# A change to a kernel

A Trainium2 kernel in raw Bass. Each change is traced through the code before it is run; then its result is given, and at the end why.

## The inputs

From the reference program:

~~~python
D_MODEL = 2048
BATCH = 1
SEQ = 256
DEPTH = 1
CHUNK = 64
D_MIX = D_MODEL
NORM_EPS = 1e-6
DSA_WIDTH = D_MIX // 2
DSA_HEAD_DIM = 128
DSA_HEADS = DSA_WIDTH // DSA_HEAD_DIM
IDX_HEADS = 16
IDX_DIM = 64
TOPK_MAX = 256
ROPE_THETA = 10000.0
RWKV_WIDTH = D_MIX - DSA_WIDTH
RWKV_HEAD_DIM = 64
RWKV_HEADS = RWKV_WIDTH // RWKV_HEAD_DIM
DECAY_LORA = 64
AICL_LORA = 64
GATE_LORA = 160
GN_EPS = 64e-5
N_GROUPS = 4
EXPERTS_PER_GROUP = 4
N_EXPERTS = N_GROUPS * EXPERTS_PER_GROUP
TOP_K_IN_GROUP = 2
D_EXPERT = 512
DSA_SPLITS = (DSA_WIDTH, DSA_WIDTH, DSA_WIDTH, IDX_HEADS * IDX_DIM, IDX_DIM, IDX_HEADS)
RWKV_SPLITS = (RWKV_WIDTH, DECAY_LORA, RWKV_WIDTH, RWKV_WIDTH, AICL_LORA, GATE_LORA)
DSA_COLS = sum(DSA_SPLITS)
RWKV_COLS = sum(RWKV_SPLITS)
IN_COLS = DSA_COLS + RWKV_COLS
A_HEADS = 8
A_EXPAND = 128
A_HEAD_V = 128
A_WIDTH = A_HEADS * A_EXPAND
A_CHUNK = 16
B_GROUPS = ((128, 1), (512, 4), (2048, 16))
B_HEADS_PER_GROUP = 4
B_HEAD_DIM = 64
C_WIDTH = 768
def setup_inputs(seed=0):
    out = dict(first_inputs(seed))
    for name, value in second_inputs(seed + 1).items():
        if name != "x":
            out[name + "_2"] = value
    return out
def setup_inputs(seed=0):
    import zlib
    import numpy as np
    out = dict(_drawn_inputs(seed))
    spreads = {}
    factors = {'q_gain': 7.277,
     'k_gain': 8.0,
     'k_k': 22.336,
     'k_a': 3.0,
     'ln_x_w': 6.824,
     'ln_x_b': 26.91,
     'b_route_group': 8.0,
     'b_route_expert': 29.315,
     'rel_bias_2': 49.662,
     'mix_norm_pre_2': 5.194,
     'mix_norm_post_2': 86.251,
     'b_gate_2': 37.926,
     'hgrn_norm_w_2': 53.989,
     'conv_b_2': 64.0,
     'conv_ln_g_2': 200.0,
     'conv_ln_b_2': 200.0,
     'mlp_norm_pre_2': 21.656,
     'mlp_norm_post_2': 88.651,
     'g_ffn': 4.797}
    for name, (base, spread) in spreads.items():
        noise = np.random.default_rng([zlib.crc32(name.encode()), seed]).standard_normal(out[name].shape)
        drawn = base * np.exp(spread * noise) if base else spread * noise
        out[name] = __import__('jax').numpy.asarray(drawn.astype(out[name].dtype))
    for name, factor in factors.items():
        out[name] = (out[name] * factor).astype(out[name].dtype)
    return out
~~~

## The kernel

This version passes the check below. Parts that the changes do not touch are left out, as marked.

~~~python
from contextlib import ExitStack
import numpy as np
import concourse.bass as bass
from concourse import mybir
F32 = mybir.dt.float32
F32R = mybir.dt.float32r
U32 = mybir.dt.uint32
ALU = mybir.AluOpType
ACT = mybir.ActivationFunctionType
AX = mybir.AxisListType
P = 128
D = 2048
S = 256
T = S // P
KT = D // P
RING = 8
FEW = 4
KC = 4
KT_HALF = KT // 2
NB = 512
HD, NH = 128, 8
IH, ID = 16, 64
AW = NH * HD
RH, RN = 16, 64
TOPK = 64
QCH = 64
# ... lines 27 to 33 left out
FE = 512
SLICES = 16
GH, GK = 8, 128
GW = GH * GK
BH, BD = 12, 64
# ... lines 39 to 41 left out
CT = CW // P
# ... lines 43 to 76 left out
def rotary(width):
    half = width // 2
    inv = np.float32(10000.0) ** (-np.arange(half, dtype=np.float32) * np.float32(2.0 / width))
    ang = (np.arange(S, dtype=np.float32)[:, None] * inv[None, :]).astype(np.float32)
    both = np.stack([np.cos(ang.astype(np.float64)), np.sin(ang.astype(np.float64))])
# ... lines 82 to 110 left out
class Steps:
    def __init__(self, engine, sem):
        self.engine, self.sem, self.n = engine, sem, 0
# ... lines 114 to 118 left out
class Ring:
    def __init__(self, nc, sem, buf):
        self.buf = buf
        self.full = [sem(f"slot{i}_full") for i in range(RING)]
        self.free = [sem(f"slot{i}_free") for i in range(RING)]
        self.loads, self.uses = [0] * RING, [0] * RING
# ... lines 125 to 127 left out
    def load(self, sp, slot, src, k, cols=NB, view=None, split_out=None):
        if split_out is None:
            sp.wait_ge(self.free[slot], k)
# ... lines 131 to 134 left out
    def first(self, sp, src, slots=RING, begin=0, view=None, split_out=lambda j: None):
# ... lines 136 to 139 left out
    def rest(self, sp, src, iters, body, split, slots=RING, beside=lambda i, j: None, at_last=lambda: None):
        per = body // slots
# ... lines 142 to 148 left out
        for j in range(slots, body):
            ap = src(iters - 1, j)
            self.load(sp, j % slots, ap, None, ap.shape[-1], None, split.out_of_ring(j - slots, iters - 1))
        for n in range(slots):
            self.loads[n] += iters * per - 1
    def done(self, engine, j, i, body, slots=RING):
        engine.wait_ge(self.free[j % slots], i * (body // slots) + (self.uses[j % slots] + j // slots + 2))
    def used(self, iters, body, slots=RING):
        for n in range(slots):
# ... lines 158 to 169 stand in the diff
        tt = slice(t * P, (t + 1) * P)
        return self.a[0][:, k, tt], self.a[1][:, k, tt]
    def begin_scalar(self, sc, cols=lambda j: NB):
        for q in range(4):
            ks = slice(q * KC, (q + 1) * KC)
            self.nc.scalar.copy(self.a[0][:, ks], self.act[:, ks]).then_inc(self.act_hi, 1)
            if q < 2:
                self.hi(sc, q, 0, cols(q))
    def begin_vector(self, ve, cols=lambda j: NB):
        for q in range(4):
            ks = slice(q * KC, (q + 1) * KC)
            ve.wait_ge(self.act_hi, q + 1)
            self.nc.vector.tensor_tensor(self.a[1][:, ks], self.act[:, ks], self.a[0][:, ks].bitcast(F32),
                                         ALU.subtract).then_inc(self.act_lo, 1)
            if q < 2:
                self.lo(ve, q, 0, cols(q))
    def begin_tensor(self, pe):
        pe.sem_inc(self.half_used, 2)
    def part_hi(self, q):
        ks = slice(q * KC, (q + 1) * KC)
        self.nc.scalar.copy(self.a[0][:, ks], self.act[:, ks]).then_inc(self.act_hi, 1)
    def part_lo(self, ve, q):
        ks = slice(q * KC, (q + 1) * KC)
        ve.wait_ge(self.act_hi, q + 1)
        self.nc.vector.tensor_tensor(self.a[1][:, ks], self.act[:, ks], self.a[0][:, ks].bitcast(F32),
                                     ALU.subtract).then_inc(self.act_lo, 1)
    def chunks(self, make, engine, i, first, last, cols=lambda j: NB):
        for j in range(first, last):
            make(engine, j, i, cols(j))
    def _half(self, j, half):
        return (j % 2) * 2 + half
    def _halves(self, j, half, i):
        return i * (2 * self.body) + (2 * j + half + 1)
    def done(self, engine, j, i=0):
        self.ring.done(engine, j, i, self.body, self.slots)
# ... lines 205 to 210 left out
    def hi_half(self, sc, j, half, i, cols=NB):
        ring, slot = self.ring, j % self.slots
        if half == 0:
            sc.wait_ge(ring.full[slot], i * (16 * (self.body // self.slots)) + 16 * (ring.uses[slot] + j // self.slots + 1))
            sc.wait_ge(self.half_used, i * self.body + (j + 1))
        else:
            self.done(sc, j - 2, i)
        ks = slice(half * self.HALF, (half + 1) * self.HALF)
        self.nc.scalar.copy(self.w[0][:, self._half(j, half), :, 0:cols],
                            self.view[:, slot, ks, 0:cols]).then_inc(self.hi_done, 1)
    def hi(self, sc, j, i, cols=NB):
        for half in range(2):
            self.hi_half(sc, j, half, i, cols)
    def lo_half(self, ve, j, half, i, cols=NB):
        ve.wait_ge(self.hi_done, self._halves(j, half, i))
        ks, q = slice(half * self.HALF, (half + 1) * self.HALF), self._half(j, half)
        self.nc.vector.tensor_tensor(self.w[1][:, q, :, 0:cols], self.view[:, j % self.slots, ks, 0:cols],
                                     self.w[0][:, q, :, 0:cols].bitcast(F32), ALU.subtract).then_inc(self.lo_done, 1)
    def lo(self, ve, j, i, cols=NB):
        for half in range(2):
            self.lo_half(ve, j, half, i, cols)
    def use_half(self, pe, j, half, out, parts, k0, first, last, cols=NB, tiles=T, i=0):
        pe.wait_ge(self.lo_done, self._halves(j, half, i))
        for k in range(self.HALF):
            kk = half * self.HALF + k
            w_hi, w_lo = (w[:, self._half(j, half), k, 0:cols] for w in self.w)
            for t in range(tiles):
                a_hi, a_lo = parts(k0 + kk, t)
                passes = [(a_hi, w_hi), (a_hi, w_lo)] + ([] if a_lo is None else [(a_lo, w_hi)])
                for n, (a, w) in enumerate(passes):
                    mm = self.nc.tensor.matmul(out(t), a, w, start=(first and k == n == 0),
                                               stop=(last and k == self.HALF - 1 and n == len(passes) - 1))
        mm.then_inc(self.half_used if half == 0 else self.ring.free[j % self.slots], 1)
    def use(self, pe, j, i, out, parts, k0, first, last, cols=NB, tiles=T):
        if not self.ready:
# ... lines 246 to 251 stand in the diff
    if isinstance(b, int):
        return view[b, c]
    return view[bass.ds(b, 1), c].rearrange("b p k n -> (b p) k n")
def inverse_root(nc, step, x, y, tmp, asked, rooted):
    step.engine.sem_inc(asked, 1)
# ... lines 257 to 265 left out
class Chip:
    def __init__(self, nc, ctx, dram):
        self.nc, self.dram = nc, dram
        self.psum = ctx.enter_context(nc.psum_tensor("psum", [P, 8, 512], F32))
        self.const = ctx.enter_context(nc.sbuf_tensor("const", [P, MAIN], F32))
        self.ring = Ring(nc, lambda n: ctx.enter_context(nc.semaphore(n)),
                         ctx.enter_context(nc.sbuf_tensor("ring", [P, RING, KC, NB], F32)))
        self.cols = ctx.enter_context(nc.sbuf_tensor("cols", [P, P], F32))
        self.warm = ctx.enter_context(nc.sbuf_tensor("warm", [P, 1], F32))
    def c(self, name):
        at, n = COL[name]
        return self.const[:, at:at + n]
    def warm_root(self):
        self.nc.scalar.activation(self.warm[:], self.c("ones")[:, 0:1], ACT.Sqrt)
class Stage:
    def __init__(self, chip, name):
        self.chip, self.name, self.ctx, self.sems = chip, name, ExitStack(), []
# ... lines 283 to 290 left out
    def sb(self, name, shape, dt=F32, align=32):
        return self.ctx.enter_context(self.chip.nc.sbuf_tensor(f"{self.name}_{name}", shape, dt, align_bytes=align))
    def sem(self, name):
        self.sems.append(self.chip.nc.alloc_semaphore(f"{self.name}_{name}"))
        return self.sems[-1]
    def steps(self, engine, name):
        return Steps(engine, self.sem(name))
class RawRows:
    BANKS = 5
    def __init__(self, chip, st, x, squares, sums, zero, split, gain):
        self.chip, self.x, self.squares, self.sums, self.zero, self.split, self.gain = chip, x, squares, sums, zero, split, gain
        self.rows = st.sb("raw_rows", [P, P])
        self.mean, self.rs, self.tmp = (st.sb(f"raw_{n}", [P, T]) for n in ("mean", "rs", "tmp"))
        (self.loaded, self.gain_in, self.rows_in, self.turned, self.copied, self.cleared, self.x_turned, self.summed,
         self.dve, self.asked, self.rooted, self.factored) = (st.sem(f"raw_{n}") for n in (
             "loaded", "gain_in", "rows_in", "turned", "copied", "cleared", "x_turned", "summed", "dve", "asked",
             "rooted", "factored"))
        self.x_in = [st.sem(f"raw_x_in{t}") for t in range(T)]
        self.par = chip.psum[:, 7, 0:NPAR]
        self.early = CC["g_mix"][1]
# ... lines 311 to 321 left out
        for name, (at, n) in CC.items():
# ... lines 323 to 328 left out
    def tensor(self, pe):
        nc, ident = self.chip.nc, self.chip.c("ident")
# ... lines 331 to 337 left out
    def turns(self, pe, first, end):
        nc, ident = self.chip.nc, self.chip.c("ident")
# ... lines 340 to 358 left out
    def part_lo(self, ve, q):
# ... lines 360 to 364 left out
        ins.then_inc(self.split.act_lo, 1)
# ... lines 366 to 371 left out
    def square(self, sc):
        for t in range(T):
            self.chip.nc.scalar.activation(self.squares[:, t], self.x[:, t], ACT.Square,
                                           accum_out=self.sums[:, t]).then_inc(self.summed, 1)
    def root(self):
        root(self.chip.nc, self.mean[:], self.rs[:], self.asked, self.rooted)
    def factors(self, ve):
# ... lines 379 to 383 left out
        ve.sem_inc(self.factored, 1)
CC = {}
_n = 0
for _k, _r in (("g_mix", KT), ("g_ffn", KT), ("mix_norm_pre_2", KT), ("mlp_norm_pre_2", KT), ("c_2", KT),
               ("conv_b_2", CT), ("conv_ln_g_2", CT), ("conv_ln_b_2", CT), ("hgrn_lb_logits_2", GH)):
    CC[_k] = (_n, _r)
    _n += _r
NPAR = _n
class Normed:
    def __init__(self, chip, st, x, y, sums, out, gain, shift=None):
        self.chip, self.x, self.y, self.sums, self.out, self.gain, self.shift = chip, x, y, sums, out, gain, shift
        self.mean, self.rs, self.tmp = (st.sb(f"n_{n}", [P, T]) for n in ("mean", "rs", "tmp"))
        self.dve, self.asked, self.rooted, self.scaled, self.turned, self.left, self.left2 = (
            st.sem(f"n_{n}") for n in ("dve", "asked", "rooted", "scaled", "turned", "left", "left2"))
        self.groups = KT // 2
    def bank(self, g):
        return self.chip.psum[:, 2 + g % 6]
    def root(self):
        root(self.chip.nc, self.mean[:], self.rs[:], self.asked, self.rooted)
    def factors(self, ve):
        nc, step = self.chip.nc, Steps(ve, self.dve)
        step(nc.vector.tensor_reduce(self.mean[:], self.sums, AX.X, ALU.add))
# ... lines 406 to 408 left out
        at = slice(q * NB, (q + 1) * NB)
        for t in range(T):
            ins = self.chip.nc.vector.tensor_scalar(self.y[:, t, at], self.x[:, t, at], self.rs[:, t:t + 1], None, ALU.mult)
            ins.then_inc(self.scaled, 1)
    def tensor(self, pe):
        nc = self.chip.nc
        for g in range(self.groups):
            pe.wait_ge(self.scaled, T * (g // 2 + 1))
            if g >= 6:
                pe.wait_ge((self.left, self.left2)[g % 2], (g - 6) // 2 + 1)
            turn(nc, pe, self.bank(g), self.chip.c("ident"),
                 [self.y[:, t, k * P:(k + 1) * P] for k in (2 * g, 2 * g + 1) for t in range(T)], self.turned)
    def leave_scalar(self, sc, q):
        g = 2 * q
        sc.wait_ge(self.turned, g + 1)
        for k in (2 * g, 2 * g + 1):
            ins = self.chip.nc.scalar.activation(self.out[:, k], self.bank(g)[:, k % 2 * S:(k % 2 + 1) * S], ACT.Identity,
                                                 scale=self.gain[:, k:k + 1],
                                                 bias=0.0 if self.shift is None else self.shift[:, k:k + 1])
        ins.then_inc(self.left, 1)
    def leave_vector(self, ve, q):
# ... lines 430 to 435 left out
        ins.then_inc(self.left2, 1)
    def parts_hi(self, sc, split):
        self.leave_scalar(sc, 0)
        for q in range(KC):
# ... lines 440 to 442 left out
            sc.wait_ge(self.left2, q + 1)
# ... lines 444 to 453 left out
class Modulation:
    def __init__(self, chip, ctx):
        nc = chip.nc
        self.chip, self.used, self.loaded, self.left, self.start = chip, 0, 0, 0, 0
        self.row = ctx.enter_context(nc.sbuf_tensor("ada_row", [P, NB], F32))
        self.copied, self.stored = (ctx.enter_context(nc.semaphore(f"ada_{n}")) for n in ("copied", "stored"))
        at = CC["c_2"][0]
        self.c = lambda k: chip.cols[:, at + k:at + k + 1].broadcast_to([P, 32])
        self.bank = lambda part: chip.psum[:, 7]
# ... lines 463 to 474 left out
        part, half = divmod(group, 2)
# ... lines 476 to 488 left out
        nc, at = self.chip.nc, CC["c_2"][0]
# ... lines 490 to 525 left out
        ring = self.chip.ring
        self.loads, self.uses, self.start = list(ring.loads), list(ring.uses), self.loaded
        self.loaded += RING
    def end(self, upto):
        ring, n = self.chip.ring, (upto - self.start) // RING
        ring.loads, ring.uses = [x + n - 1 for x in self.loads], [x + n for x in self.uses]
# ... lines 532 to 535 left out
    def use(self, pe, n):
        ring, nc = self.chip.ring, self.chip.nc
        for j in range(self.used, self.used + n):
            part, k = divmod(j, KT)
            if k == 0 and part:
                pe.wait_ge(self.copied, part)
            pe.wait_ge(ring.full[j % RING], 16 * (self.uses[j % RING] + (j - self.start) // RING + 1))
            self.product(pe, j, ring.buf[:, j % RING]).then_inc(ring.free[j % RING], 1)
        self.used += n
# ... lines 545 to 550 left out
    def leave(self, sc):
        last = self.left * KT + KT - 1
# ... lines 553 to 565 left out
def rwkv(chip, mixT, x1, vt, bonus, ada):
    nc, d, bank = chip.nc, chip.dram, chip.psum
# ... lines 568 to 575 left out
    half = lambda i: slice(H * i, H * i + H)
    heads = lambda a: a.rearrange("p t (h c) -> p t h c", h=RH)
    with Stage(chip, "rw") as st:
        cur = st.sb("cur", [P, T, CUR])
        sig_w, rate = (st.sb(n, [P, T, AW]) for n in ("sig_w", "rate"))
        kk, gate = (x1[:, t].rearrange("p (t n) -> p t n", t=T) for t in range(T))
# ... lines 582 to 584 left out
        norm, stat, newton = (st.sb(n, [P, T, RH]) for n in ("norm", "stat", "newton"))
# ... lines 586 to 595 left out
        low = pool_[:, 10240:10240 + 4 * S].rearrange("p (j s) -> p j s", j=4)
# ... lines 597 to 623 left out
        at = lambda r0, a, n: d["proj1"][r0:r0 + S, DSA_COLS + a:DSA_COLS + a + n].rearrange("(t p) n -> p t n", p=P)
# ... lines 625 to 824 left out
                        mm = nc.tensor.transpose(bank[0:n, j, t * P:(t + 1) * P], cur[:, t, at_:at_ + n], chip.c("ident"))
# ... lines 826 to 1020 left out
ORDER_OUT = [(0, 0), (0, 1), (1, 0), (1, 1), (0, 2), (0, 3), (1, 2), (1, 3)] + [(b, c) for b in (2, 3) for c in range(KC)]
def mix_output(chip, mixT, x1, vt, bonus, ada, weights, next_weights):
    nc, d, ring, bank = chip.nc, chip.dram, chip.ring, chip.psum
    body, turns_at, spare = len(ORDER_OUT), 3, 8
# ... lines 1025 to 1027 left out
    sq, gate, v = tall(x1[:, 0]), tall(x1[:, 1]), tall(vt[:])
    pair = lambda b: slice((b % 2) * T, (b % 2) * T + T)
    last = lambda b: max(j for j, at in enumerate(ORDER_OUT) if at[0] == b)
# ... lines 1031 to 1033 left out
        split = Split(st, ring, mixT, body, slots=FEW)
        lnr = st.sb("lnr", [P, 2, AW])
        norm, stat, newton = (st.sb(n, [P, T, RH]) for n in ("norm", "stat", "newton"))
        x_in, left, rows_in, dve, centred, squared, asked, rooted, ready, turned, moved = (
            st.sem(n) for n in ("x_in", "left", "rows_in", "dve", "centred", "squared", "asked", "rooted", "ready",
                                "turned", "moved"))
# ... lines 1040 to 1157 left out
SLOTS = AT[3] + CAP[3]
PITCH, ALIGN = 280, 64
BOTH = 3
LOW = (0, SLOTS + CAP[3], SLOTS + CAP[3] + P, SLOTS)
class RouteInputs:
    def __init__(self, chip, st):
        self.d = chip.dram
        self.w, self.b = st.sb("w", [P, KT, NG + NE]), st.sb("b", [P, NG + NE])
        self.masks = st.sb("masks", [P, NCONST - RT0])
        self.w_in, self.b_in, self.masks_in = (st.sem(n) for n in ("w_in", "b_in", "masks_in"))
# ... lines 1168 to 1175 left out
    nc, bank = chip.nc, chip.psum
    with Stage(chip, name) as st:
        mean, scale, tmp = st.sb("mean", [P, T]), st.sb("scale", [P, T]), st.sb("tmp", [P, T])
        summed, dve, asked, rooted, scaled, turned, hi_made, lo_made = (
            st.sem(n) for n in ("summed", "dve", "asked", "rooted", "scaled", "turned", "hi_made", "lo_made"))
# ... lines 1181 to 1223 left out
class Routing:
    def __init__(self, ctx, nc):
        sb = lambda n, s, dt=F32, align=32: ctx.enter_context(nc.sbuf_tensor(f"rt_{n}", s, dt, align_bytes=align))
        self.order = sb("order", [P, NG], mybir.dt.int32)
        self.share, self.slot_share = sb("share", [P, T, EPG]), sb("slot_share", [P, NG, EPG])
        self.parts = [sb(f"a_{n}", [P, KT, S], F32R, ALIGN) for n in ("hi", "lo")]
        self.slot_parts = sb("s", [P, KT, T * PITCH], F32R)
# ... lines 1231 to 1234 left out
        at = group[ROUNDS[s][0]] * EPG + ROUNDS[s][1]
# ... lines 1236 to 1238 left out
    nc, d, bank = chip.nc, chip.dram, chip.psum
# ... lines 1240 to 1242 left out
        w_parts = [st.sb(f"w_{n}", [P, KT, N], F32R) for n in ("hi", "lo")]
# ... lines 1244 to 1252 left out
        ahead, orders = st.sb("ahead", [P, T, NG]), st.sb("orders", [P, NG])
        slots = st.sb("slots", [P, T, SLOTS], F32R)
        exact = slots[:].bitcast(F32)
        y_hi, y_lo = (st.sb(f"y_{n}", [P, T, D], F32R) for n in ("hi", "lo"))
# ... lines 1257 to 1434 left out
N_UP, PAIRED, LAST = 8, 8, len(ROUNDS) - 1
# ... lines 1436 to 1442 left out
    both = "U0 t U1 d0 U2 d1 U3 d2 d3 U4 u0 U5 u1 U6 u2 U7 u3 u4 T u5 D0 u6 D1 u7 D2 D3"
# ... lines 1444 to 1451 left out
CHUNKS, TURNS_AT = chunk_order()
def experts(chip, x1, rt, back, he, sums, ada, mod, modc, squares, source, next_weights):
    nc, ring, bank, d = chip.nc, chip.ring, chip.psum, chip.dram
    n_up, last, body = N_UP, LAST, len(CHUNKS)
    paired = lambda s: PAIRED < s < last
# ... lines 1457 to 1459 left out
    both = lambda s: rank(s) == BOTH
    wide = lambda s: T * rows(s) if both(s) else rows(s)
    half = CAP[BOTH]
    gate_bank, up_bank = (lambda s: 6 if both(s) and paired(s) else 0), (lambda s: 7 if both(s) and paired(s) else 2)
# ... lines 1464 to 1468 left out
    with Stage(chip, "moe") as st:
        split = Split(st, ring, None, body, ready=rt.parts, align=ALIGN)
        heT = [st.sb(f"heT_{n}", [P, KC, S], F32R, ALIGN) for n in ("hi", "lo")]
# ... lines 1472 to 1475 left out
        act_done, he_done, turned, heT_hi, heT_lo, added, placed, returned = (
            st.sem(n) for n in ("act_done", "he_done", "turned", "heT_hi", "heT_lo", "added", "placed", "returned"))
# ... lines 1478 to 1492 left out
        with nc.Block() as block:
# ... lines 1494 to 1503 left out
                def up(s, q, j):
                    to = (gate_bank, up_bank)[q // KC](s)
                    if q == 0 and s > PAIRED + 1 and rank(s) == 0:
                        pe.wait_ge(added, 4 * (s - 2) + 3)
                    if q == 0 and s == PAIRED + 2:
                        pe.wait_ge(returned, 4 * rank(PAIRED - 1))
                    split.use(pe, j, 0, lambda t: bank[0:wide(s), to + t], parts(s),
                              q % KC * KC, q % KC == 0, q % KC == KC - 1, tiles=tiles(s))
# ... lines 1512 to 1526 left out
                def turn_he(s):
                    n = rows(s)
                    if s:
                        pe.wait_ge(added, 4 * s if s > PAIRED else 4 * (s - 1) + tiles(s))
                    pe.wait_ge(he_done, s + 1)
                    for k in range(KC):
                        for t in range(tiles(s)):
                            at = (k % 2 * T + t if rank(s) == 0 else k) * P
                            mm = nc.tensor.transpose(bank[:, 4 + (k // 2 if rank(s) == 0 else 0), at:at + n],
                                                     he[0:n, t, k * P:(k + 1) * P], chip.c("ident")[0:n, 0:n])
                    mm.then_inc(turned, 1)
# ... lines 1538 to 1565 left out
            def _(sc):
                hi = lambda j0, first, end: split.chunks(split.hi, sc, 0, j0 + first, j0 + end)
                def f(s, j):
                    n = rows(s)
                    ring.done(sc, j, 0, body)
                    if both(s):
                        nc.scalar.copy(he[0:half, 1], bank[half:2 * half, gate_bank(s)]).then_inc(below, 1)
                        return
                    nc.scalar.activation(he[0:n, 0:tiles(s)], bank[0:n, 0:tiles(s)], ACT.Silu).then_inc(act_done, 1)
# ... lines 1575 to 1580 left out
                def turned_hi(s):
                    sc.wait_ge(turned, s + 1)
                    if rank(s) == 0:
                        for k in range(2):
                            ins = nc.scalar.copy(heT[0][:, 2 * k:2 * k + 2], flat(k))
                    else:
                        ins = nc.scalar.copy(heT[0][:, :, 0:rows(s)], one_tile[:, :, 0:rows(s)])
                    ins.then_inc(heT_hi, 1)
# ... lines 1589 to 1613 left out
            def _(ve):
                lo = lambda j0, first, end: split.chunks(split.lo, ve, 0, j0 + first, j0 + end)
# ... lines 1616 to 1635 left out
                def turned_lo(s):
                    ve.wait_ge(heT_hi, s + 1)
                    if rank(s) == 0:
                        for k in range(2):
                            ks = slice(2 * k, 2 * k + 2)
                            ins = nc.vector.tensor_tensor(heT[1][:, ks], flat(k), heT[0][:, ks].bitcast(F32), ALU.subtract)
                    else:
                        n = rows(s)
                        lower = heT[0][:, :, n:2 * n] if both(s) else heT[1][:, :, 0:n]
                        ins = nc.vector.tensor_tensor(lower, one_tile[:, :, 0:n], heT[0][:, :, 0:n].bitcast(F32),
                                                      ALU.subtract)
                    ins.then_inc(heT_lo, 1)
# ... lines 1648 to 1701 left out
def feed_forward(chip, act, out, weights, per, x, squares0, gain, shift, part, post):
    nc, ring, bank, d = chip.nc, chip.ring, chip.psum, chip.dram
# ... lines 1704 to 1706 left out
    n_up = 4
    one = n_up + KC
    body, last = one * per, SLICES - 1
# ... lines 1710 to 1719 stand in the diff
        filled, spent, pool, row_made = [st.sem(f"filled{n}") for n in range(2)], st.sem("spent"), st.sem("pool"), st.sem("row_made")
        n_sums = st.sb("n_sums", [P, T, 2])
        norm = Normed(chip, st, x, out, n_sums[:], act, gain, shift)
        r_ss, r_rs, r_nt = (st.sb(n, [P, T]) for n in ("r_ss", "r_rs", "r_nt"))
        r_dve, r_asked, r_rooted, r_summed, n_summed, cleared = (
            st.sem(n) for n in ("r_dve", "r_asked", "r_rooted", "r_summed", "n_summed", "cleared"))
# ... lines 1726 to 1733 stand in the diff
            st.sem(n) for n in ("rows_in", "dve", "squared", "asked", "rooted", "summed", "stored"))
        he_parts = lambda k, t: tuple(x[:, k, t * P:(t + 1) * P] for x in heT)
        final = at(rounds, left, 4, 1)
        def steps(engine, step):
            with engine.Fori(0, rounds) as i:
                for e in range(per):
# ... lines 1740 to 1742 left out
        with nc.Block() as block:
            @block.sync
            def _(sp):
# ... lines 1746 to 1752 left out
                def rows_late():
                    sp.wait_ge(split.act_lo, KT // KC)
                    sp.dma_start(bias, row(d["b_ada_2"][:, at_row])).then_inc(rows_in, 16)
                    sp.dma_start(weight[:], row(d[post])).then_inc(rows_in, 16)
                ring.rest(sp, weights, SLICES // per, body, split, FEW, beside, rows_late)
# ... lines 1758 to 1760 left out
                        sp.wait_ge(summed, 2 * t + n + 1)
                        sp.dma_start(to[t][:, cols], x[:, t, cols]).then_inc(stored, 16)
# ... lines 1763 to 1798 stand in the diff
                mm.then_inc(row_made, 1)
                down(rounds, left, base(left))
            @block.gpsimd
            def _(po):
                step = Steps(po, pool)
                c0 = CC["c_2"][0]
                for k in range(KT):
# ... lines 1806 to 1813 left out
                            step(nc.gpsimd.tensor_tensor(total[:, n], total[:, n], x[:, n], ALU.add))
                    po.sem_inc(spent, 1)
# ... lines 1816 to 1835 stand in the diff
                for n in range(2 * T):
                    t, h = divmod(n, 2)
                    sc.wait_ge(r_summed, n + 1)
                    nc.scalar.activation(out[:, t, half_row(h)], x[:, t, half_row(h)], ACT.Square,
                                         accum_out=n_sums[:, t, h:h + 1]).then_inc(n_summed, 1)
                norm.root()
# ... lines 1842 to 1851 stand in the diff
                        nc.scalar.activation(warm[:], chip.c("ones")[:, 0:1], ACT.Sqrt)
                    sc.wait_ge(added, final + b + 1)
                    for t in range(T):
                        if b:
                            sc.wait_ge(squared, T * (b - 1) + t + 1)
                        nc.scalar.activation(act_[:, t], out[:, t, b * NB:(b + 1) * NB], ACT.Square,
                                             accum_out=squares[:, t, b:b + 1]).then_inc(squared, 1)
                root(nc, ss[:], rs[:], asked, rooted)
# ... lines 1860 to 1875 stand in the diff
                    cols = slice(b * NB, (b + 1) * NB)
                    nc.vector.tensor_tensor(out[:, :, cols], out[:, :, cols], bank[:, pair(b):pair(b) + 2],
# ... lines 1878 to 1890 stand in the diff
                inverse_root(nc, rstep, r_ss[:], r_rs[:], r_nt[:], r_asked, r_rooted)
                for n in range(2 * T):
# ... lines 1893 to 1898 left out
                for q in range(KC):
                    norm.scale(q)
                norm.parts_lo(ve, split, lambda: split.lo_half(ve, 0, 1, 0), lambda: split.lo(ve, 1, 0))
                ve.wait_ge(norm.turned, norm.groups)
                for b in range(4):
                    lo(0, 0, 2 + b, 3 + b)
# ... lines 1905 to 1914 stand in the diff
                    at_b = slice(b * NB, (b + 1) * NB)
                    vstep(nc.vector.tensor_tensor(gate[:, at_b], bank[:, b], bias[:, at_b], ALU.add))
                    vstep(nc.vector.tensor_tensor(gate[:, at_b], gate[:, at_b], weight[:, at_b], ALU.mult))
                for b in range(4):
                    if b < 2:
                        lo(rounds, base(left), 2 + b, 3 + b)
                    if b:
                        done = slice((b - 1) * NB, b * NB)
# ... lines 1923 to 1925 left out
                ve.wait_ge(added, final + 4)
# ... lines 1927 to 1938 left out
        mm = nc.tensor.transpose(bank[:, q * P:(q + 1) * P], x, ident)
# ... lines 1940 to 1942 left out
class Ticks:
    def __init__(self, *parts):
        self.now, self.parts = 0, [[part, next(part)] for part in parts]
# ... lines 1946 to 1951 left out
        while any(due is not None for _, due in self.parts):
            self()
class Rooms:
    def __init__(self, chip, st):
        self.slots = chip.ring.buf[:, FEW:].rearrange("p s k n -> p (s k n)")
        self.work = None
        self.tab, self.most, self.total = st.sb("tab", [BUCKETS + 1, BH]), st.sb("most", [P, 2, 1]), st.sb("total", [P, 2, 1])
# ... lines 1959 to 1964 left out
class BiasRows:
    def __init__(self, chip, st, rooms):
        self.chip = chip
        self.vec = tiled(rooms.flat(0, BH * BVEC), BVEC)
        self.tabw = tiled(rooms.flat(BH * BVEC, BH * P), P)[0:BUCKETS + 1]
        self.hot = tiled(rooms.flat(BH * BVEC + BH * P, len(GROUPS) * BVEC), BVEC)[0:BUCKETS + 1]
        self.tab = rooms.tab
        self.tab_in, self.dve, self.wide, self.made, self.vecs, self.stored = (
            st.sem(n) for n in ("tab_in", "tab_dve", "wide", "bias_made", "vecs", "rows_out"))
# ... lines 1974 to 2003 left out
class Convolution:
    C0, PAD = 4 * GW + 3 * BW, CK - 1
    TAPS = 11
    def __init__(self, chip, st, rooms, yT, start, stored):
        self.chip, self.start, self.stored = chip, start, stored
# ... lines 2009 to 2011 left out
        self.a, self.sq = tiled(rooms.slot(1, 0, T * CW), CW), tiled(rooms.slot(1, 0, CT * S), S)
# ... lines 2013 to 2020 left out
        self.end = start + self.TAPS + 2 * CK
# ... lines 2022 to 2029 left out
        for x, at in ((self.a, self.C0), (self.g, self.C0 + CW)):
            sp.dma_start(x, d["proj2"][:, at:at + CW].rearrange("(t p) n -> p t n", p=P)).then_inc(self.ag_in, 16)
    def tensor(self, pe, bias):
        chip, nc, bank = self.chip, self.chip.nc, self.chip.psum
# ... lines 2034 to 2053 left out
        nc, bank = self.chip.nc, self.chip.psum
# ... lines 2055 to 2069 left out
        nc, bank, acc, step = self.chip.nc, self.chip.psum, self.acc, Steps(ve, self.dve)
# ... lines 2071 to 2077 left out
        n, done = step.n, CT // 2
# ... lines 2079 to 2115 left out
        self.chip, self.yT, self.start, self.stored = chip, yT, start, stored
# ... lines 2117 to 2123 left out
        self.z, self.o, self.sq = self.kh, wide(qh), wide(kh)
        self.at, self.at01 = tiled(rooms.flat(2 * W, GH * T * P), P), tiled(rooms.slot(0, 0, GH * P), P)
# ... lines 2126 to 2139 left out
        self.after = start + self.FIRST + self.EACH * self.LEVELS
# ... lines 2141 to 2163 left out
        nc, bank = self.chip.nc, self.chip.psum
# ... lines 2165 to 2206 left out
        nc, bank, step = self.chip.nc, self.chip.psum, Steps(sc, self.act)
# ... lines 2208 to 2257 left out
        nc, bank, step = self.chip.nc, self.chip.psum, Steps(ve, self.dve)
        at_, n = CC["hgrn_lb_logits_2"]
        logits = self.chip.cols[:, at_:at_ + n]
        e, lb, la, l1, kT, pre, suf, qh, kh, at = (self.e, self.lb, self.la, self.l1, self.kT, self.pre, self.suf, self.qh,
                                                   self.kh, self.at)
# ... lines 2263 to 2488 left out
    def __init__(self, chip, st, rooms, yT, part, post):
        self.chip, self.yT, self.post = chip, yT, post
        self.at = slice(part * D, (part + 1) * D)
        self.merged = yT[:].rearrange("p (t k) s -> p t (k s)", t=T)
        one = T * NB
        self.gate = [[tiled(rooms.slot(0, (3 * n + b) * one, one), NB) for b in range(3)] for n in range(2)]
        self.row, self.bias, self.weight = (rooms.slot(0, at, D) for at in (6 * one, 0, 3 * one))
        self.parts = [st.sb(f"m_{n}", [P, KT, S], F32R, 512) for n in ("hi", "lo")]
        self.junk = st.sb("junk", [P, NB])
        self.gates_in = [st.sem(f"gates_in{n}") for n in range(2)]
        (self.used, self.taken, self.dve, self.turned, self.m_hi, self.m_lo, self.row_in, self.rows_in, self.row_made,
         self.squared, self.left) = (
            st.sem(f"mg_{n}") for n in ("used", "taken", "dve", "turned", "m_hi", "m_lo", "row_in", "rows_in", "row_made",
                                        "squared", "left"))
# ... lines 2503 to 2655 left out
                def square(b):
                    for t in range(T):
                        sc.wait_ge(mg.left, T * b + t + 1)
                        if b or t:
                            sc.wait_ge(mg.squared, T * b + t)
                        nc.scalar.activation(mg.junk[:], bank[:, of_span(b % 3).start + t], ACT.Square,
                                             accum_out=squares[:, t, b:b + 1]).then_inc(mg.squared, 1)
# ... lines 2663 to 3332 left out
~~~

## The check

Each version is built for the chip and then run in the instruction-level simulator with its race detector on. The run must end, and the outputs must be finite and agree with the reference within bounds. A version can fail by a data race, a semaphore race, a deadlock, NaN or inf, wrong values, a read of memory that it has not written, or a refusal by the build. The simulator fills memory that was never written with NaN and refuses most reads of bytes that still belong to an earlier tile.

## Change 1, to the kernel above

~~~diff
--- before.py
+++ after.py
@@ -158,12 +158,16 @@
             self.uses[n] += iters * body // slots
 class Split:
     HALF = KC // 2
-    def __init__(self, stage, ring, act, body, ready=None, slots=RING, width=NB, view=None, align=512):
+    def __init__(self, stage, ring, act, body, ready=None, slots=RING, width=NB, view=None, align=512, paired=False):
         self.view = ring.buf if view is None else view
         self.ring, self.act, self.body, self.nc = ring, act, body, stage.chip.nc
         self.ready, self.slots = ready is not None, slots
         self.w = [stage.sb(f"w_{n}", [P, 4, self.HALF, width], F32R, align) for n in ("hi", "lo")]
-        self.a = ready if self.ready else [stage.sb(f"a_{n}", [P, KT, S], F32R, align) for n in ("hi", "lo")]
+        if paired:
+            self.both = stage.sb("a_both", [P, KT, 2, S], F32R, align)
+            self.a = [self.both[:, :, n] for n in range(2)]
+        else:
+            self.a = ready if self.ready else [stage.sb(f"a_{n}", [P, KT, S], F32R, align) for n in ("hi", "lo")]
         self.hi_done, self.lo_done, self.half_used, self.act_hi, self.act_lo = (
             stage.sem(n) for n in ("hi_done", "lo_done", "half_used", "act_hi", "act_lo"))
     def parts(self, k, t):
@@ -246,6 +250,18 @@
             pe.wait_ge(self.act_lo, k0 // KC + 1)
         for half in range(2):
             self.use_half(pe, j, half, out, parts, k0, first and half == 0, last and half == 1, cols, tiles, i)
+    def use_turned(self, pe, j, half, out, k0, first, last, i=0):
+        pe.wait_ge(self.lo_done, self._halves(j, half, i))
+        q, n_out = self._half(j, half), NB // P
+        for k in range(self.HALF):
+            kk = k0 + half * self.HALF + k
+            for f in range(n_out):
+                cols = slice(f * P, (f + 1) * P)
+                self.nc.tensor.matmul(out(f), self.w[0][:, q, k, cols], self.both[:, kk].rearrange("p a s -> p (a s)"),
+                                      start=first and k == 0, stop=False)
+                mm = self.nc.tensor.matmul(out(f)[:, 0:S], self.w[1][:, q, k, cols], self.both[:, kk, 0],
+                                           start=False, stop=last and k == self.HALF - 1)
+        mm.then_inc(self.half_used if half == 0 else self.ring.free[j % self.slots], 1)
 def weight_blocks(w, cols):
     return w.rearrange("(c k p) (b n) -> b c p k n", p=P, k=KC, n=cols)
 def chunk_of(view, b, c):
@@ -1710,10 +1726,9 @@
     rounds, left = divmod(last, per)
     pair = lambda b: 4 if b % 2 == 0 else 6
     base = lambda e: n_up + e * one
-    up_bank = lambda e: (e + 1) % per * T
     at = lambda i, e, step, first: i * (per * step) + (e * step + first)
     with Stage(chip, "mlp") as st:
-        split = Split(st, ring, act, body, slots=FEW)
+        split = Split(st, ring, act, body, slots=FEW, paired=True)
         spare = ring.buf[:, FEW:].rearrange("p s k n -> p s (k n)")
         tiles, total = (spare[:, 0], spare[:, 1]), spare[:, 2]
         w_part = d["w_ada_2"][0][:, at_row].rearrange("(k p) n -> k p n", p=P)
@@ -1726,8 +1741,9 @@
         half_row = lambda h: slice(h * (D // 2), (h + 1) * (D // 2))
         act_, he = st.sb("act", [P, T, FE]), st.sb("he", [P, T, FE])
         heT = [st.sb(f"heT_{n}", [P, KC, S], F32R, 512) for n in ("hi", "lo")]
-        act_done, he_done, turned, heT_hi, heT_lo, added = (
-            st.sem(n) for n in ("act_done", "he_done", "turned", "heT_hi", "heT_lo", "added"))
+        low, sq = (a[:].rearrange("p t (k s) -> p (t k) s", s=S) for a in (act_, he))
+        low_out, summed_up, he_done, heT_hi, heT_lo, added = (
+            st.sem(n) for n in ("low_out", "summed_up", "he_done", "heT_hi", "heT_lo", "added"))
         weight, squares, warm = st.sb("weight", [P, D]), st.sb("squares", [P, T, D // NB]), st.sb("warm", [P, 1])
         ss, rs, nt = (st.sb(n, [P, T]) for n in ("ss", "rs", "nt"))
         rows_in, dve, squared, asked, rooted, summed, stored = (
@@ -1763,36 +1779,27 @@
                 sp.wait_ge(stored, 16 * 2 * T)
             @block.tensor
             def _(pe):
-                def up(i, e, j0, first, end):
-                    for j in range(first, end):
-                        split.use(pe, j0 + j, i, lambda t: bank[:, up_bank(e) + t], split.parts,
-                                  j * KC, j == 0, j == n_up - 1)
+                def up(i, j0):
+                    for j in range(n_up):
+                        pe.wait_ge(split.act_lo, j + 1)
+                        for half in range(2):
+                            split.use_turned(pe, j0 + j, half, lambda f: bank[:, f], j * KC, j == half == 0,
+                                             j == n_up - 1 and half == 1, i)
                 def down(i, e, j0):
                     pe.wait_ge(heT_lo, at(i, e, 1, 1))
                     for b in range(4):
                         if b > 0:
                             pe.wait_ge(added, at(i, e, 4, b))
                         split.use(pe, j0 + b, i, lambda t, b=b: bank[:, pair(b) + t], he_parts, 0, True, True)
-                def turn_he(i, e):
-                    pe.wait_ge(he_done, at(i, e, 1, 3))
-                    for k in range(KC):
-                        for t in range(T):
-                            q = k % 2 * T + t
-                            mm = nc.tensor.transpose(bank[:, 4 + k // 2, q * P:(q + 1) * P],
-                                                     he[:, t, k * P:(k + 1) * P], chip.c("ident"))
-                    mm.then_inc(turned, 1)
                 def step(i, e):
-                    up(i, e, base(e), 0, n_up // 2)
-                    pe.wait_ge(added, at(i, e, 4, 1))
-                    turn_he(i, e - 1)
-                    up(i, e, base(e), n_up // 2, n_up)
+                    pe.wait_ge(summed_up, at(i, e, 1, 1))
+                    up(i, base(e))
                     down(i, e, base(e) + n_up)
                 split.begin_tensor(pe)
                 norm.tensor(pe)
-                up(0, -1, 0, 0, n_up)
+                up(0, 0)
                 steps(pe, step)
-                pe.wait_ge(added, at(rounds, left, 4, 0))
-                turn_he(rounds, left - 1)
+                pe.wait_ge(he_done, SLICES)
                 pe.wait_ge(spent, KT)
                 for b in range(4):
                     mm = nc.tensor.matmul(bank[:, b], chip.c("ones"), total[:, b * NB:(b + 1) * NB], start=True, stop=True)
@@ -1816,20 +1823,18 @@
             @block.scalar
             def _(sc):
                 hi = lambda i, j0, first, end: split.chunks(split.hi, sc, i, j0 + first, j0 + end)
-                def f(i, e, j):
+                def low_part(i, e, j):
                     ring.done(sc, j, i, body, FEW)
-                    sc.wait_ge(he_done, at(i, e, 1, 2))
-                    nc.scalar.activation(act_[:], bank[:, up_bank(e):up_bank(e) + T], ACT.Relu).then_inc(act_done, 1)
-                def turned_hi(i, e):
-                    sc.wait_ge(turned, at(i, e, 1, 1))
-                    for k in range(2):
-                        ins = nc.scalar.copy(heT[0][:, 2 * k:2 * k + 2], bank[:, 4 + k].rearrange("p (k s) -> p k s", k=2))
-                    ins.then_inc(heT_hi, 1)
+                    nc.scalar.copy(low, bank[:, 0:KC, S:2 * S]).then_inc(low_out, 1)
+                def square_hi(i, e):
+                    sc.wait_ge(he_done, at(i, e, 1, 1))
+                    ring.done(sc, base(e) - 1, i, body, FEW)
+                    nc.scalar.copy(heT[0][:], sq).then_inc(heT_hi, 1)
                 def step(i, e):
                     hi(i, base(e), 2, 4)
-                    turned_hi(i, e)
+                    square_hi(i, e)
                     hi(i, base(e), 4, 6)
-                    f(i, e, base(e) + 3)
+                    low_part(i, e, base(e) + 3)
                     hi(i, base(e), 6, one + 2)
                 root(nc, r_ss[:], r_rs[:], r_asked, r_rooted)
                 split.hi(sc, 0, 0)
@@ -1842,10 +1847,10 @@
                 split.hi(sc, 1, 0)
                 norm.parts_hi(sc, split)
                 hi(0, 0, 2, 6)
-                f(0, -1, 3)
+                low_part(0, -1, 3)
                 hi(0, 0, 6, n_up + 2)
                 steps(sc, step)
-                turned_hi(rounds, left)
+                square_hi(rounds, left)
                 hi(rounds, base(left), 2, KC)
                 for b in range(D // NB):
                     if b == D // NB - 1:
@@ -1860,16 +1865,14 @@
             @block.vector
             def _(ve):
                 lo = lambda i, j0, first, end: split.chunks(split.lo, ve, i, j0 + first, j0 + end)
-                def f(i, e):
-                    ve.wait_ge(act_done, at(i, e, 1, 2))
-                    nc.vector.tensor_tensor(he[:], act_[:], act_[:], ALU.mult).then_inc(he_done, 1)
-                def turned_lo(i, e):
+                def square(n):
+                    ve.wait_ge(low_out, n)
+                    nc.vector.tensor_tensor(low, low, bank[:, 0:KC, 0:S], ALU.add).then_inc(summed_up, 1)
+                    ve.wait_ge(summed_up, n)
+                    nc.vector.scalar_tensor_tensor(sq, low, 0.0, low, ALU.max, ALU.mult).then_inc(he_done, 1)
+                def square_lo(i, e):
                     ve.wait_ge(heT_hi, at(i, e, 1, 1))
-                    for k in range(2):
-                        ks = slice(2 * k, 2 * k + 2)
-                        ins = nc.vector.tensor_tensor(heT[1][:, ks], bank[:, 4 + k].rearrange("p (k s) -> p k s", k=2),
-                                                      heT[0][:, ks].bitcast(F32), ALU.subtract)
-                    ins.then_inc(heT_lo, 1)
+                    nc.vector.tensor_tensor(heT[1][:], sq, heT[0][:].bitcast(F32), ALU.subtract).then_inc(heT_lo, 1)
                 def add(i, e, b, j):
                     ring.done(ve, j, i, body, FEW)
                     ve.wait_ge(added, at(i, e, 4, b + 1))
@@ -1878,13 +1881,12 @@
                                             ALU.add).then_inc(added, 1)
                 def step(i, e):
                     lo(i, base(e), 2, 4)
-                    turned_lo(i, e)
+                    square_lo(i, e)
                     lo(i, base(e), 4, n_up + 2)
-                    f(i, e)
+                    square(at(i, e, 1, 2))
                     for b in range(4):
                         lo(i, base(e), n_up + 2 + b, n_up + 3 + b)
                         add(i, e, b, base(e) + n_up + b)
-                ve.sem_inc(he_done, 1)
                 rstep = Steps(ve, r_dve)
                 rstep(nc.vector.tensor_reduce(r_ss[:], squares0[:], AX.X, ALU.add))
                 rstep(nc.vector.tensor_scalar(r_ss[:], r_ss[:], 1.0 / D, 1e-6, ALU.mult, ALU.add))
@@ -1905,10 +1907,10 @@
                     nc.vector.memset(out[:, :, b * NB:(b + 1) * NB], 0.0).then_inc(cleared, 1)
                 ve.wait_ge(cleared, 4)
                 ve.sem_inc(added, 1)
-                f(0, -1)
+                square(1)
                 vstep = Steps(ve, dve)
                 steps(ve, step)
-                turned_lo(rounds, left)
+                square_lo(rounds, left)
                 ve.wait_ge(rows_in, 32)
                 ve.wait_ge(row_made, 1)
                 for b in range(4):
~~~

### Trace

1. The hunks in diff order.
   - `Split.__init__` gains `paired`: one tile `a_both` [P, KT, 2, S], with `self.a` as two strided views.
   - `use_turned` is new: the weights are stationary, the activations move, and it writes `out(f)` for f = 0..3.
   - `feed_forward`: `up_bank` is dropped and `paired=True` is set.
   - `act_` and `he` are viewed as `low` and `sq` [P, 4, 256]. Semaphores `act_done` and `turned` go; `low_out` and `summed_up` come.
   - Tensor queue: `up` writes `bank[:, f]`, banks 0 to 3. `turn_he` goes, with its waits on `he_done` and on `added`. The tail waits `he_done` SLICES.
   - Scalar queue: `f` becomes `low_part`, and `turned_hi` becomes `square_hi`.
   - Vector queue: `f` becomes `square`, `turned_lo` becomes `square_lo`, and the initial `ve.sem_inc(he_done, 1)` goes.

2. `a_both` holds KT·2·S·4 = 32768 bytes per partition, the same as the two 16 KiB tiles before, so space is unchanged. `self.both[:, :, n]` is [P, 16, 256] with row step 512 elements; the partition stays dim 0. `self.both[:, kk]` is 512 contiguous elements, so "p a s -> p (a s)" merges. Both halves of KC group j are written before `act_lo` reaches j+1, and `up` quotes `pe.wait_ge(split.act_lo, j + 1)`. For j = 3 that is 4, the last of the four increments. The wait matches `k0 // KC + 1` in the old `use`.

3. Arithmetic of `use_turned`. The stationary slice is 128 columns, the moving operand 512 and the output one 2 KiB bank. Columns 0:256 get w_hi·a_hi and then w_lo·a_hi; 256:512 get w_hi·a_lo. `start=first and k == 0`, with `j == half == 0`, is true once per bank, at chunk 0, half 0, k 0, and it covers the whole bank. The second matmul adds where the bits are set. The first matmul never carries stop; the Trainium skill says `last_mm` acts like flag 0. The value is the same three-product sum as before.

4. Weight slots: `use_turned` waits `lo_done` at `_halves(j, half, i)` and increments `half_used` on half 0 and `ring.free` on half 1, exactly as `use_half` does. The ring counts balance.

5. `low` and `sq`. `low_part` copies `bank[:, 0:KC, S:2 * S]` to `low`. `square(1)` waits `low_out` 1, adds one PSUM operand, waits `summed_up` 1, then forms max(low, 0)·low. VectorE has one tensor input from PSUM, which is legal. In step (0,0) `low_part` rewrites `low` only after `square_hi` on the same queue waited `he_done` 1, so the reader is finished. At trip n the same pair is `he_done` n+1 against `square(n+2)`. `sq` is rewritten after `square_lo` waited `heT_hi`, so the scalar copy has read it; the other reader is an earlier instruction of the vector queue, which the wait on `summed_up` in `square` covers.

6. Does dropping `turn_he` expose `heT` to overwriting while `down` still reads it? `square_hi` has `ring.done(sc, base(e) - 1, i, body, FEW)`. For e = 1, base is 12 and chunk 11 is the last `down` chunk of step 0. For e = 0, i = 1, chunk 3 of iteration 1 is global body+3, which is the last `down` chunk of e = per-1. `square_lo` follows through `heT_hi`. That reuse is ordered.

7. The removed `pe.wait_ge(added, at(i, e, 4, 1))` guarded banks 4 and 5. `down` at b = 0 now rests on `heT_lo` n+1, issued by the vector queue after the earlier step's `add` for b = 3, which itself waited `added` at 4n and so saw b = 2 complete. Banks 6 and 7 keep `pe.wait_ge(added, at(i, e, 4, b))`, 4n+1 at b = 1. Closed.

8. Banks 0 to 3 between slices: the tensor step waits `summed_up` n+1. That increment comes from the vector add, which itself waited `low_out`, so both readers are done. At the tail, `he_done` 16 covers the last slice before the ones matmuls write banks 0 to 3.

9. The first `up(0, 0)` has no `summed_up` wait; what was in banks 0 to 3 before it? `norm.tensor(pe)` runs just ahead on the same queue, with `bank(g)` = `2 + g % 6` for g = 0..7: banks 2, 3, 4, 5, 6, 7, 2, 3. So g = 6 (k 12, 13) is in bank 2 and g = 7 (k 14, 15) in bank 3. The old first `up(0, -1, ...)` used `up_bank(-1)` = 0, banks 0 and 1 only, clear of these. The new one writes banks 2 and 3 from its first chunk.

10. Which line holds those writes until g = 6 and g = 7 are read? At j = 0 the tensor queue waits `act_lo` 1 and `lo_done` 1. `act_lo` 1 means k 0..3 are split, that is groups 0 and 1 left PSUM. Bank 2's g = 6 is read by `leave_scalar(sc, 3)`, and bank 3's g = 7 is a vector leave counted by `left2`. The tensor queue waits `left` or `left2` only inside `norm.tensor`, at value (g-6)//2+1 = 1, before it writes g = 6 and 7 themselves.

11. Could the scalar queue finish all leaves before part 0? `parts_hi` does `leave_scalar(sc, 0)`, then loops over q with `sc.wait_ge(self.left2, q + 1)` inside. Lines 440 to 442 and 444 to 453 are left out, so the exact prefetch is not shown. The shape is a pipeline, and part 0 needs only groups 0 and 1. No printed line makes `act_lo` 1 depend on `leave_scalar(sc, 3)`. `lo_done` 1 concerns weights alone.

12. Consequence: at chunk 0, f = 2, `start=True` writes bank 2 over the transposed k 12, 13 while ScalarE may still be reading or have yet to read it; f = 3 does likewise in bank 3 against VectorE. That is an unordered write against a read in the same bank and quadrants, which the Trainium skill's PSUM page names a collision too. Groups 6 and 7 would also carry wrong data into `act`, later in the run.

13. Weighing: the later-slice reuse, `heT` and `added` all close. The open place is step 9, met at the very first up-projection, before any output exists. The hidden lines of `parts_hi` and `parts_lo` could in principle drain everything first, which keeps some doubt. The forecast is a data race on PSUM banks 2 and 3.

Verdict before the run: it fails with a data race (chance of passing: 10 in 100).

### Result

The version failed with a data race.

~~~text
PsumBankConflict: PSUM bank conflict (core 0): PE WRITE(psum) and the earlier Activation READ(psum) both use PSUM bank 2, partitions 0-31, and nothing orders them: the earlier instruction is Activation instruction #1482 and engine PE is only synchronized with Activation instructions through #1477.
Prior Instruction I-24708 : ACT Activation out=[dt.float32@h2T_set+3328:[[4096, 128], [1, 256]]] in=[dt.float32@psum_set+1280:[[4096, 128], [1, 256]], dt.float32@modc_set+61:[[96, 128], [1, 1]], dt.float32@modc_set+77:[[96, 128], [1, 1]], 0] func=ActivationFunctionType.Identity  update:S[mlp_n_left]++1
Current Instruction I-23281 :  PE Matmult out=[dt.float32@psum_set+1024:[[4096, 128], [1, 512]]] in=[dt.float32r@mlp_a_both_set:[[8192, 128], [1, 512]], dt.float32r@mlp_w_hi_set+256:[[4096, 128], [1, 128]]] start_tensor_calc=True stop_tensor_calc=False tile_size=(128, 128) tile_position=(0, 0) 
~~~

## Trying a fix

Steps 9 to 12 found it: Activation #1482 reads bank 2 (`psum_set+1280`, k 13), beyond #1477; the PE matmul writes `psum_set+1024`. `out(f)` now reaches banks 2 and 3, so `up(0, 0)` must await every `left` and `left2` increment, four each.

~~~diff
--- before.py
+++ after.py
@@ -1798,4 +1798,6 @@
                 split.begin_tensor(pe)
                 norm.tensor(pe)
+                pe.wait_ge(norm.left, norm.groups // 2)
+                pe.wait_ge(norm.left2, norm.groups // 2)
                 up(0, 0)
                 steps(pe, step)
~~~

Both waits reach 4, the count after `leave_scalar` and the vector leave have emptied groups 6 and 7, so banks 2 and 3 are free. Chunks 0 and 1 are split without any product of `up`, and chunk 2 follows `parts_hi`, so a deadlock is unlikely; the left-out loops keep some doubt. Later slices wait on `summed_up`. A hidden second fault, perhaps over the missing stop flag on columns 256:512, is the remaining risk. Chance of passing: 82 in 100.

The patched version passed the check.

The run confirms that waiting for both counts removes the reported pair and brings no deadlock; it was not run on a chip. The patch cures the fault. "`up(0, 0)` must await every `left` and `left2` increment" is too strong: f = 0 and f = 1 write banks 0 and 1, so the wait is needed only from f = 2. Before it come only the four matmuls of f = 0 and f = 1 at the first k; that much overlap with the leaves is given up. The `left2` line was not tested alone.

## Why change 1 failed

A queue that starts a new phase in a PSUM bank needs a wait or a barrier that covers the bank's last reader on another engine; its own program order does not order it after that reader. Before the change, banks 2 and 3 could be written by an up-projection only in a later slice, after the first one had waited `act_lo` 4, by which k 12 to 15 had left PSUM and been split.

A run on a chip could go wrong (not run): the Trainium skill's PSUM page says such a pair raises `PSUM_COLLISION` when the two accesses overlap in time, and a matmul that runs first would overwrite group 6 before it is read.

The trace in hindsight. The forecast was right, and steps 9 to 12 decided it. The result settles the doubt in steps 11 and 13: the left-out lines of `parts_hi` do not order the last read of bank 2 before chunk 0. The bank 3 pair against VectorE is likely by the same count, but no run shows it; the patched version waits for both counts. Step 2 rested partly on left-out lines for the `act_lo` increments.

To carry over. When a change moves a matmul's output to more PSUM banks, list what earlier work, on any queue, left in each new bank and find the wait that covers its last reader, including the first trip outside the loop.
